# A change to a kernel

A Trainium2 kernel in raw Bass. Each change is traced through the code before it is run; then its result is given, and at the end why.

## The inputs

From the reference program:

~~~python
D_MODEL = 1024
BATCH = 1
SEQ = 1024
DEPTH = 2
DEC_BATCH = 8
DEC_SEQ = 16
PAST_LEN = 256
CHUNK = 64
HGRN_BLOCK = 16
N_AB = (DEPTH + 1) // 2
N_C = DEPTH // 2
H_A = 8
HD_A = 64
W_A = H_A * HD_A
LORA_W = 64
LORA_A = 64
LORA_G = 128
A_COLS = 3 * W_A + LORA_W + LORA_A + LORA_G
A_SPLITS = (W_A, 2 * W_A, 3 * W_A, 3 * W_A + LORA_W, 3 * W_A + LORA_W + LORA_A)
LNX_EPS = 64e-5
H_B = 16
HD_B = 64
W_B = H_B * HD_B
G_B = 2
N_B = 128
CONV_W = 4
XBC = W_B + 2 * G_B * N_B
B_COLS = W_B + XBC + H_B
IN_AB = A_COLS + B_COLS
MIX_AB = W_A + W_B
H_C = 8
DK_C = 128
DV_C = 128
W_C = H_C * DK_C
IN_C = 4 * W_C
D_FF = -(-8 * D_MODEL // (3 * 256)) * 256
kernel_name = 'rwkv7_mamba2_hgrn2_streaming_encoder_step'
~~~

The reference program's inputs, by name, type and shape:

~~~text
x_prompt: float32 [1, 1024, 1024]
x_sample: float32 [8, 16, 1024]
state_rwkv: float32 [8, 1, 8, 64, 64]
state_rwkv_shift: float32 [8, 1, 1792]
state_ssm: float32 [8, 1, 16, 64, 128]
state_conv: float32 [8, 1, 3, 1536]
state_hgrn: float32 [8, 1, 8, 128, 128]
c_prompt: float32 [1, 1024]
c_sample: float32 [8, 1024]
norm_mix_w: float32 [2, 1024]
norm_ffn_w: float32 [2, 1024]
norm_out_w: float32 [1024]
ada_w: float32 [2, 1024, 6144]
ada_b: float32 [2, 6144]
w_in_ab: float32 [1, 1024, 4368]
w_out_ab: float32 [1, 1536, 1024]
mu_a: float32 [1, 1792]
w0: float32 [1, 512]
w2: float32 [1, 64, 512]
a0: float32 [1, 512]
a2: float32 [1, 64, 512]
g2: float32 [1, 128, 512]
k_k: float32 [1, 512]
k_a: float32 [1, 512]
r_k: float32 [1, 8, 64]
lnx_w: float32 [1, 512]
lnx_b: float32 [1, 512]
conv_w: float32 [1, 4, 1536]
conv_b: float32 [1, 1536]
dt_bias: float32 [1, 16]
a_log: float32 [1, 16]
d_skip: float32 [1, 16]
norm_b_w: float32 [1, 1024]
w_in_c: float32 [1, 1024, 4096]
w_out_c: float32 [1, 1024, 1024]
lb_param: float32 [1, 1024]
norm_c_w: float32 [1, 1024]
w_gate: float32 [2, 1024, 2816]
w_up: float32 [2, 1024, 2816]
w_down: float32 [2, 2816, 1024]
~~~

## The kernel

This version passes the check below. Parts that the changes do not touch are left out, as marked.

~~~python
import math
from contextlib import ExitStack, contextmanager
import concourse.bass as bass
from concourse import mybir
F32 = mybir.dt.float32
F32R = mybir.dt.float32r
ACT = mybir.ActivationFunctionType
ALU = mybir.AluOpType
ds = bass.ds
P = 128
D = 1024
KD = D // P
TP = 1024
NS, LS = 8, 16
T = TP + NS * LS
# ... lines 16 to 18 left out
CH = 384
NCH = T // CH
# ... lines 21 to 26 left out
KACT = 12
# ... lines 28 to 42 left out
HALO = 3
# ... lines 44 to 268 left out
        ins = nc.tensor.matmul(out[32 * u:32 * u + SEQS, :], g.scT[:, k, :], w[:, u * GW:(u + 1) * GW],
                               start=(k == 0), stop=(k == KD - 1))
# ... lines 271 to 286 left out
    at = quad * 16
# ... lines 288 to 292 left out
    at = ROW_A["norm_ffn_w" if which else "norm_mix_w"] + layer * KD
# ... lines 294 to 363 left out
class Norm:
    def __init__(self, nc, g, ph, ring, layer, which, sq, tail=True, room=None):
# ... lines 366 to 369 left out
        self.rstd = ph.sb("rstd", [P, T])
        self.bias = ph.sb("bias", [P, 2, SHIFTS])
        (self.hi_done, self.ready, self.ms_step, self.samples_ready, self.sq_done, self.summed,
         self.ln_done, self.rstd_done, self.taken) = ph.sems(
            "hi_done ready ms_step samples_ready norm_sq summed ln_done rstd_done taken")
    def sums(self, pe, chunks):
        for c in chunks:
            if c == 0 and self.tail:
                pe.wait_ge(self.sq_done, 1)
            if c == 2:
                pe.wait_ge(self.ln_done, 1)
            parts = (self.g.sumsq, self.sq) if self.tail else (self.g.sumsq,)
            for x in parts:
                ins = self.nc.tensor.matmul(self.ring.acc[:, c % 2, 3, 0:CH], self.g.ones[:, :],
                                            x[:, c * CH:(c + 1) * CH], start=x is parts[0], stop=x is parts[-1])
            ins.then_inc(self.summed, 1)
    def first_tiles(self, pe, shift_products=None, shift_turn=None, shift_taken=None):
        ring, g = self.ring, self.g
        lo, hi = range(KD // 2), range(KD // 2, KD)
        def columns(k, low):
            pe.wait_ge(self.ready if low else self.hi_done, k + 1)
        def products(u, ks, chunks, before=None):
# ... lines 392 to 412 left out
    def scalar(self, act, shift_rows=None):
# ... lines 414 to 418 left out
        if self.tail:
            nc.scalar.activation(self.sq, g.xT[:, KD - 1, :], ACT.Square).then_inc(self.sq_done, 1)
# ... lines 421 to 426 left out
        act.wait_ge(self.ln_done, NCH)
        nc.scalar.activation(self.rstd[:, :], self.rstd[:, :], ACT.Exp, scale=-0.5).then_inc(self.rstd_done, 1)
    def vector(self, dve, meanwhile=None):
        nc, g = self.nc, self.g
        self.ring.first_half_low(dve, KD)
        for k in range(KD):
            dve.wait_ge(self.hi_done, k + 1)
            nc.vector.scalar_tensor_tensor(g.hL[:, k, 0:TP], g.xT[:, k, 0:TP], self.sc[:, k, 0:1],
                                           g.hH[:, k, 0:TP].bitcast(F32), ALU.mult, ALU.subtract
                                           ).then_inc(self.ready, 1)
        if meanwhile:
            meanwhile()
        dve.wait_ge(self.rstd_done, 1)
# ... lines 440 to 451 left out
        for at, n in shifts:
# ... lines 453 to 456 left out
        for at, n in shifts:
# ... lines 458 to 461 left out
        nc, acc = self.nc, self.ring.acc
# ... lines 463 to 472 left out
    def take(self, dve, s, u, out, rows=P):
        self.normed(dve, s, u, ((out[:, 0:T].rearrange("p (c n) -> p c n", n=CH), 0, NCH, 0, CH, None),), rows)
        self.nc.vector.tensor_scalar(out[:, 0:TP], out[:, 0:TP], self.bias[0:rows, u, 0:1], None, ALU.add)
        return self.shift_samples(out[:, TP:T].rearrange("p (s t) -> p s t", t=LS), u, rows).then_inc(self.taken, 1)
class Ring:
# ... lines 478 to 482 left out
        self.acc = ph.ps("acc", [P, 2, 4, BANK])
        names = ph.sems("raw_in0 raw_in1 hi_half0 hi_half1 split0 split1 mult0 mult1 used0 used1 held half_split0 half_split1")
        self.raw_in, self.hi_half, self.split, self.mult, self.used = (names[i:i + 2] for i in range(0, 10, 2))
        self.held, self.half_split = names[10], names[11:]
    def load(self, sp, s, u, kt, src, at, cols=P):
        if is_zero(s) and u == 0:
            return
        at = reg(sp, at)
# ... lines 491 to 504 left out
    def split_step(self, pool, s, u, kt, cols=P, by_half=False, others=False):
# ... lines 506 to 511 left out
        pool.sem_inc(self.held, 1)
        if not is_zero(s):
            pool.wait_ge(self.mult[u], s)
            pool.sem_inc(self.held, 1)
# ... lines 516 to 530 left out
    def multiply(self, pe, s, u, kt, xH, xL, before=None, rows=P, wide=False, by_half=False, ks=None, passed=None):
# ... lines 532 to 543 left out
        ins = self.products(u, kt, ks, range(NCH), xH, xL, parts if before or by_half else None, rows, wide, passed)
        if ks[-1] == kt - 1:
            ins.then_inc(self.mult[u], 1)
    def products(self, u, kt, ks, chunks, xH, xL, before=None, rows=P, wide=False, passed=None):
# ... lines 548 to 563 left out
        for k in ks:
# ... lines 565 to 568 left out
            if passed and k != ks[-1]:
                ins.then_inc(passed, 1)
# ... lines 571 to 588 left out
def project_gates(nc, g, weights):
# ... lines 590 to 600 left out
    with Phase(nc, "in_c") as ph:
        first_out, room = ph.sb("out", [P, T]), ph.sb("out_room", [P, HALF * CH])
        out = (first_out[:, :], room[:, 0:T])
        room2 = ph.sb("room2", [P, HALF * CH])
# ... lines 605 to 608 left out
        sums = g.sums
# ... lines 610 to 622 left out
        def _(sp):
# ... lines 624 to 630 left out
            def park(j):
                for k in range(j * parks, (j + 1) * parks):
                    sp.dma_start(g.hidden[k * P:(k + 1) * P, :], g.xT[:, k, :]).then_inc(parked, 16)
# ... lines 634 to 665 left out
        def _(pool):
# ... lines 667 to 698 left out
            def sums_of_pair(j):
                i = j - half - 1
                if i == 0:
                    pool.wait_ge(parked, 16 * KD)
                    pool.wait_ge(m.near1, j)
# ... lines 704 to 719 left out
        def _(act):
# ... lines 721 to 741 left out
            def take_u3(j):
                room_free(act, 1, j)
                m.take_u3(act, j)
            m.act_first(act)
            for j in range(1, n_pairs):
                i = j - 1
                if j > 1:
                    m.act_ahead(act, j)
                if kind(i, 0) == FORGET:
# ... lines 751 to 753 left out
                    take_u3(i)
                    softplus(i)
                    m.act_second(act, j)
                    def meanwhile():
                        keys_of(i)
# ... lines 759 to 765 stand in the diff
                        activate(i, 0)
                        take_u3(i)
                        m.act_second(act, j)
                    def meanwhile():
# ... lines 770 to 772 left out
            take_u3(n_pairs - 1)
            activate(n_pairs - 1, 1)
        @block.vector
        def _(dve):
            tt, stt = nc.vector.tensor_tensor, nc.vector.scalar_tensor_tensor
            def weigh(j):
                at = ROW_B["norm_c_w"] + head(j)
                dve.wait_ge(act_done[1], j + 1)
                nc.vector.tensor_scalar(out[1], out[1], g.colB[:, at:at + 1], None, ALU.mult).then_inc(weighted, 1)
# ... lines 782 to 788 left out
            def logs(j):
                if j > half:
                    dve.wait_ge(keys_stored, 16 * forgets(j))
                dve.wait_ge(log_ln, forgets(j + 1))
# ... lines 793 to 803 stand in the diff
                room_free(dve, 0, j)
                m.take_far(dve, j, 0)
                m.add_c11(dve, j)
                m.add_c12(dve, j)
                m.weigh1(dve, j)
                if kind(j, 0) == FORGET:
                    size(j)
                m.take2(dve, j)
                if kind(j, 0) == FORGET:
                    logs(j)
                m.take_far(dve, j, 1)
            weigh(n_pairs - 1)
def project_mixers(nc, g, A):
# ... lines 817 to 819 left out
    with Phase(nc, "in_ab") as ph:
        ring = Ring(nc, g, ph, KD)
        acc, mult, used = ring.acc, ring.mult, ring.used
        cols, work = g.cols, g.work
        out = ph.sb("out", [P, 2, T])
        norm = Norm(nc, g, ph, ring, 0, 0, None, tail=False, room=out[:, 0, :])
        (stored0, stored1, zeroed, whole, copied, mixed_, taken, shifted, tap, conv_done, silu_done, gate_done) = ph.sems(
            "stored0 stored1 zeroed whole copied mixed tails_taken shifted tap conv_done silu_done gate_done")
# ... lines 828 to 890 left out
        def _(act):
# ... lines 892 to 902 left out
            def halo(n):
                u, i = n % 2, order[n]
                if i >= 2:
                    act.wait_ge(taken, i - 1)
                before = seq(cols[:, u], HALO + TP)[:, :, 0:HALO]
# ... lines 908 to 928 left out
            for n in range(NAB):
# ... lines 930 to 932 left out
                if n in GATE:
# ... lines 934 to 936 left out
                    act.wait_ge(norm.taken, n - JZ + 1)
# ... lines 938 to 948 left out
            act.wait_ge(norm.taken, JX - JZ + 1)
# ... lines 950 to 953 left out
        def _(dve):
# ... lines 955 to 967 left out
            def take(n):
                u, i = n % 2, order[n]
                if i >= 2:
                    dve.wait_ge(taken, i - 1)
# ... lines 972 to 984 left out
            def tails(n):
                u = n % 2
                v = cols[:, u, TP:TP + SEQS * (HALO + LS)].rearrange("p (s c) -> p s c", c=HALO + LS)[:, :, 0:TAIL]
                nc.vector.tensor_copy(g.tails[:, n, :].rearrange("p (s c) -> p s c", c=TAIL), v).then_inc(taken, 1)
# ... lines 989 to 1031 left out
class GatedAdd:
# ... lines 1033 to 1036 left out
    def vector(self, dve, s, u, first, before, last):
        nc, g, acc, gate = self.nc, self.g, self.ring.acc, self.gate
# ... lines 1039 to 1047 left out
        if not (isinstance(turn, int) and before + turn < 2):
            dve.wait_ge(self.added, turn + (before - 1))
# ... lines 1050 to 1056 left out
        if last and turn != KD - 1:
            x = g.xT[:, ds(n, 1), :].rearrange("p o c -> p (o c)")
            dve.wait_ge(self.added, turn + (before + 1))
# ... lines 1060 to 1064 left out
def mixer_out(nc, g, weights, parts, gate, name, following, states_out, room=None, parked=None):
    kt = max(parts)
    with Phase(nc, name) as ph:
# ... lines 1068 to 1071 left out
        hi_done, lo_done, passed = ph.sems("hi_done lo_done passed")
# ... lines 1073 to 1078 left out
        def _(sp):
            for k0, n, first in table:
# ... lines 1081 to 1086 left out
                else:
                    for s in range(half):
                        load(s)
                        for k in (2 * s, 2 * s + 1):
                            sp.dma_start(g.xT[:, k, :], parked[k * P:(k + 1) * P, :]).then_inc(g.x_in[s], 16)
# ... lines 1092 to 1102 left out
        def _(pe):
            for k0, n, first in table:
                def before(k, low):
                    pe.wait_ge(lo_done if low else hi_done, k0 + k + 1)
# ... lines 1107 to 1113 left out
                else:
                    steps(pe, first + 1, half - 2, multiply)
                    ring.multiply(pe, first + half - 1, 0, n, aH, aL)
                    ring.multiply(pe, first + half - 1, 1, n, aH, aL, passed=passed)
        @block.scalar
        def _(act):
            for k0, n, first in table:
                for k in range(n):
                    if first:
                        act.wait_ge(*((passed, k + 1) if k < n - 1 else (ring.mult[1], first)))
# ... lines 1124 to 1153 left out
                    steps(dve, first + 1, half - 2, add_tiles)
                    add(first + half - 1, 0)
                    rests(*table[i + 1][:2])
                    add(first + half - 1, 1)
# ... lines 1158 to 1163 stand in the diff
        self.nc, self.g, self.N, self.out, self.tail, self.sq = nc, g, groups, (out1, out2), tail, room2[:, 0:T]
        self.first_in, self.first = g.first_in, 16 * g.firsts
        self.BH, self.BL = (ph.sb(n, [P, 7, HALF, CH], F32R) for n in ("BH", "BL"))
# ... lines 1167 to 1173 stand in the diff
        self.acc = ph.ps("acc", [P, 8, BANK])
        self.sc, self.sh = g.scale[:, layer, which, :, :], g.modcol(layer, 3 * which)
        self.A11, self.A12, self.A21, self.A22 = (
            g.raw[:, n, k * HALF:(k + 1) * HALF, :] for n in range(2) for k in range(2))
        (self.raw1_in, self.raw2_in, self.b_hi, self.t_hi, self.h_hi, self.b_lo, self.t_lo, self.h_lo, self.diff_half,
         self.diff_set, self.ms_step, self.samples_ready, self.sq_done, self.sums_mm, self.ln_done, self.rstd_done) = ph.sems(
            "raw1_in raw2_in b_hi t_hi h_hi b_lo t_lo h_lo diff_half "
            "diff_set ms_step samples_ready sq_done sums_mm ln_done rstd_done")
        self.a11_hi, self.a12_hi, self.s1_hi, self.s2_hi, self.s4_hi, self.a22_hi, self.s3_hi, self.a21_hi = ph.sems(
            "a11_hi a12_hi s1_hi s2_hi s4_hi a22_hi s3_hi a21_hi")
        self.a11_lo, self.a12_lo, self.s1_lo, self.s2_lo, self.s4_lo, self.a22_lo, self.s3_lo, self.a21_lo = ph.sems(
            "a11_lo a12_lo s1_lo s2_lo s4_lo a22_lo s3_lo a21_lo")
        self.s1_set, self.s2_set, self.s4_set, self.s3_set = ph.sems("s1_set s2_set s4_set s3_set")
        (self.p1_mm, self.p2_mm, self.p5_mm, self.p6_mm, self.p3_mm, self.p7_mm, self.p4_mm, self.far1a_mm, self.far1_mm,
         self.far2b_mm, self.far2_mm) = ph.sems("p1_mm p2_mm p5_mm p6_mm p3_mm p7_mm p4_mm far1a_mm far1_mm far2b_mm far2_mm")
        (self.p1_copied, self.u2_copied, self.u3_copied, self.c11_done, self.c12_half, self.c12_done, self.c22_done,
         self.c21_done, self.near1, self.near2, self.far1_out, self.far2_out, self.far1_added, self.far2_added) = ph.sems(
            "p1_copied u2_copied u3_copied c11_done c12_half c12_done c22_done "
            "c21_done near1 near2 far1_out far2_out far1_added far2_added")
    def load1(self, sp, j, src):
        if j == 0:
            return
        sp.wait_ge(self.s3_set, j)
        sp.dma_start(self.g.raw[:, 0], src).then_inc(self.raw1_in, 16)
    def load2(self, sp, j, src):
        if j:
            sp.wait_ge(self.s3_set, j)
            sp.wait_ge(self.a21_lo, j)
        sp.dma_start(self.g.raw[:, 1], src).then_inc(self.raw2_in, 16)
    def low(self, pool, slot, src, hi, n, lo):
        pool.wait_ge(hi, n)
        self.nc.gpsimd.tensor_tensor(self.WL[:, slot], src, self.WH[:, slot].bitcast(F32), ALU.subtract).then_inc(lo, 1)
    def sums(self, pool, j):
        tt, S = self.nc.gpsimd.tensor_tensor, self.S
        pool.wait_ge(self.raw2_in, 16 * (j + 1))
        if j:
            pool.wait_ge(self.s3_lo, j)
        tt(S[:, 0], self.A21, self.A22, ALU.add).then_inc(self.s1_set, 1)
        pool.wait_ge(self.s1_set, j + 1)
        if j:
            pool.wait_ge(self.s4_lo, j)
        tt(S[:, 1], S[:, 0], self.A11, ALU.subtract).then_inc(self.s2_set, 1)
    def differences(self, pool, j):
        tt, S = self.nc.gpsimd.tensor_tensor, self.S
        pool.wait_ge(self.s2_lo, j + 1)
        tt(S[:, 1], self.A12, S[:, 1], ALU.subtract).then_inc(self.s4_set, 1)
        pool.wait_ge(self.s1_lo, j + 1)
        tt(S[:, 0], self.A11, self.A21, ALU.subtract).then_inc(self.s3_set, 1)
    def samples_high(self, act):
        copy, at = self.nc.scalar.copy, CH - NS * LS
        act.wait_ge(self.ms_step, 1)
        copy(self.hH[:, :, at:CH], self.ms).then_inc(self.ms_step, 1)
# ... lines 1226 to 1243 stand in the diff
        low(pool, 2, self.A11, self.a11_hi, j + 1, self.a11_lo)
        if meanwhile:
            meanwhile()
        low(pool, 3, self.A12, self.a12_hi, j + 1, self.a12_lo)
        self.sums(pool, j)
        low(pool, 0, S[:, 0], self.s1_hi, j + 1, self.s1_lo)
        low(pool, 1, S[:, 1], self.s2_hi, j + 1, self.s2_lo)
        self.differences(pool, j)
        low(pool, 2, S[:, 1], self.s4_hi, j + 1, self.s4_lo)
        low(pool, 3, self.A22, self.a22_hi, j + 1, self.a22_lo)
        low(pool, 0, S[:, 0], self.s3_hi, j + 1, self.s3_lo)
        low(pool, 1, self.A21, self.a21_hi, j + 1, self.a21_lo)
    def product(self, slot, bank, x, start=True, stop=True, n=CH, before=None):
        for k in range(HALF):
            if before:
                before(k)
            for w, lows in ((self.WH, (0, 1)), (self.WL, (0,))):
                for low in lows:
                    ins = self.nc.tensor.matmul(self.acc[:, bank, 0:n], w[:, slot, k, :], x(low, k),
                                                start=start and k == 0 and w is self.WH and low == 0,
                                                stop=stop and k == HALF - 1 and w is self.WL, skip_group_check=True)
        return ins
    def mixed(self, slot, bank, which, **more):
        return self.product(slot, bank, lambda low, k: (self.BH, self.BL)[low][:, which, k, :], **more)
    def far(self, slot, bank, half, first, before=None):
        return self.product(slot, bank, lambda low, k: (self.hH, self.hL)[low][:, half * HALF + k, 0:CH + SHIFTS],
                            start=first, stop=not first, n=CH + SHIFTS, before=before)
    def token_sums(self, pe, c):
        if c == 0 and self.tail:
            pe.wait_ge(self.sq_done, 1)
        if c == 2:
            pe.wait_ge(self.ln_done, 1)
        parts = (self.g.sumsq, self.sq) if self.tail else (self.g.sumsq,)
        for x in parts:
            ins = self.nc.tensor.matmul(self.acc[:, BSUM + c % 2, 0:CH], self.g.ones[:, :], x[:, c * CH:(c + 1) * CH],
                                        start=x is parts[0], stop=x is parts[-1])
        ins.then_inc(self.sums_mm, 1)
# ... lines 1281 to 1311 stand in the diff
        pe.wait_ge(self.far1_out, j)
        far(2, BFAR1, 0, True).then_inc(self.far1a_mm, 1)
        pe.wait_ge(self.u3_copied, j)
        mixed(2, BX, B11, stop=False).then_inc(self.p1_mm, 1)
        pe.wait_ge(self.a12_lo, j + 1)
        far(3, BFAR1, 1, False).then_inc(self.far1_mm, 1)
        pe.wait_ge(self.c21_done, j)
        mixed(3, BY, B21).then_inc(self.p2_mm, 1)
        pe.wait_ge(self.s1_lo, j + 1)
        pe.wait_ge(self.c22_done, j)
        mixed(0, BZ, T1).then_inc(self.p5_mm, 1)
        pe.wait_ge(self.s2_lo, j + 1)
        pe.wait_ge(self.p1_copied, j + 1)
        mixed(1, BX, T2, start=False, stop=False).then_inc(self.p6_mm, 1)
        pe.wait_ge(self.s4_lo, j + 1)
        pe.wait_ge(self.c12_done, j)
        mixed(2, BV, B22).then_inc(self.p3_mm, 1)
        pe.wait_ge(self.a22_lo, j + 1)
        pe.wait_ge(self.far2_out, j)
        far(3, BFAR2, 1, True).then_inc(self.far2b_mm, 1)
        pe.wait_ge(self.s3_lo, j + 1)
        pe.wait_ge(self.u2_copied, j + 1)
        mixed(0, BX, T3, start=False).then_inc(self.p7_mm, 1)
        pe.wait_ge(self.c11_done, j + 1)
        mixed(3, BY, T4).then_inc(self.p4_mm, 1)
        pe.wait_ge(self.a21_lo, j + 1)
        far(1, BFAR2, 0, False).then_inc(self.far2_mm, 1)
    def high(self, slot, src, hi):
        self.nc.scalar.copy(self.WH[:, slot], src).then_inc(hi, 1)
    def scaled(self, out, src, k, signal):
        self.nc.scalar.activation(out, src, ACT.Copy, scale=self.sc[:, k, 0:1]).then_inc(signal, 1)
    def direct(self, which, half, c):
        for k in range(HALF):
            self.scaled(self.BH[:, which, k, :], self.g.xT[:, half * HALF + k, c * CH:(c + 1) * CH], half * HALF + k, self.b_hi)
# ... lines 1346 to 1352 stand in the diff
        self.nc.scalar.copy(self.out[0][:, 0:CH], self.acc[:, BX, 0:CH]).then_inc(self.p1_copied, 1)
    def take_u2(self, act, j):
        act.wait_ge(self.p6_mm, j + 1)
        self.nc.scalar.copy(self.out[0][:, CH:2 * CH], self.acc[:, BX, 0:CH]).then_inc(self.u2_copied, 1)
    def take_u3(self, act, j):
# ... lines 1358 to 1370 stand in the diff
            act.wait_ge(self.sums_mm, c + 1)
            nc.scalar.activation(self.rstd[:, c * CH:(c + 1) * CH], self.acc[:, BSUM + c % 2, 0:CH], ACT.Ln,
                                 bias=g.eps[:, 0:1], scale=1.0 / D).then_inc(self.ln_done, 1)
        act.wait_ge(self.first_in, self.first)
        high(2, self.A11, self.a11_hi)
# ... lines 1376 to 1418 stand in the diff
        self.high(2, self.A11, self.a11_hi)
    def act_second(self, act, j):
        act.wait_ge(self.p4_mm, j)
        act.wait_ge(self.far2b_mm, j)
        self.high(3, self.A12, self.a12_hi)
    def act_group(self, act, j, free1, after_s2=None):
        high, S = self.high, self.S
        act.wait_ge(self.p7_mm, j)
        act.wait_ge(self.s1_set, j + 1)
        high(0, S[:, 0], self.s1_hi)
        act.wait_ge(self.far2_mm, j)
        act.wait_ge(self.s2_set, j + 1)
        high(1, S[:, 1], self.s2_hi)
# ... lines 1432 to 1434 left out
        self.take_p1(act, j)
        act.wait_ge(self.s4_set, j + 1)
        high(2, S[:, 1], self.s4_hi)
        act.wait_ge(self.far1_mm, j + 1)
        act.wait_ge(self.p2_mm, j + 1)
        high(3, self.A22, self.a22_hi)
        act.wait_ge(self.p5_mm, j + 1)
        act.wait_ge(self.s3_set, j + 1)
        high(0, S[:, 0], self.s3_hi)
        self.take_u2(act, j)
        high(1, self.A21, self.a21_hi)
    def low_direct(self, dve, which, half, c, n):
        for k in range(HALF):
            dve.wait_ge(self.b_hi, n * HALF + k + 1)
            self.nc.vector.scalar_tensor_tensor(
                self.BL[:, which, k, :], self.g.xT[:, half * HALF + k, c * CH:(c + 1) * CH], self.sc[:, half * HALF + k, 0:1],
                self.BH[:, which, k, :].bitcast(F32), ALU.mult, ALU.subtract).then_inc(self.b_lo, 1)
    def low_of_difference(self, dve, which, n):
# ... lines 1453 to 1459 stand in the diff
            ins = self.nc.vector.scalar_tensor_tensor(
                room[:, k, :], self.g.xT[:, half * HALF + k, c * CH:(c + 1) * CH], self.sc[:, half * HALF + k, 0:1],
                room[:, k, :], ALU.mult, ALU.subtract)
# ... lines 1463 to 1473 stand in the diff
            ins = tt(self.hL[:, :, a:a + n], self.sh[:, :, 0:n], self.hH[:, :, a:a + n].bitcast(F32), ALU.subtract)
        ins.then_inc(self.samples_ready, 1)
        for k in range(KD):
            dve.wait_ge(self.h_hi, k + 1)
# ... lines 1478 to 1498 stand in the diff
        dve.wait_ge(self.p1_copied, j + 1)
        self.nc.vector.tensor_tensor(v, v, self.acc[:, BY, 0:CH], ALU.add).then_inc(self.c11_done, 1)
    def add_c12(self, dve, j):
        v, tt = self.out[0][:, CH:2 * CH], self.nc.vector.tensor_tensor
        dve.wait_ge(self.p5_mm, j + 1)
        dve.wait_ge(self.u2_copied, j + 1)
        tt(v, v, self.acc[:, BZ, 0:CH], ALU.add).then_inc(self.c12_half, 1)
        dve.wait_ge(self.p3_mm, j + 1)
        dve.wait_ge(self.c12_half, j + 1)
        tt(v, v, self.acc[:, BV, 0:CH], ALU.add).then_inc(self.c12_done, 1)
    def weigh1(self, dve, j):
        v = self.out[0][:, 0:2 * CH]
        dve.wait_ge(self.c12_done, j + 1)
        self.nc.vector.tensor_tensor(v, v, self.rstd[:, 0:2 * CH], ALU.mult).then_inc(self.near1, 1)
    def take2(self, dve, j):
        tt, out = self.nc.vector.tensor_tensor, self.out[1]
        dve.wait_ge(self.u3_copied, j + 1)
        tt(out[:, CH:2 * CH], out[:, 0:CH], self.acc[:, BZ, 0:CH], ALU.add).then_inc(self.c22_done, 1)
        dve.wait_ge(self.p4_mm, j + 1)
        tt(out[:, 0:CH], out[:, 0:CH], self.acc[:, BY, 0:CH], ALU.add).then_inc(self.c21_done, 1)
        dve.wait_ge(self.c21_done, j + 1)
        v = out[:, 0:2 * CH]
        tt(v, v, self.rstd[:, 0:2 * CH], ALU.mult).then_inc(self.near2, 1)
    def take_far(self, dve, j, n):
        tt, out, bank = self.nc.vector.tensor_tensor, self.out[n], (BFAR1, BFAR2)[n]
        out_done, bias = (self.far1_out, self.far2_out)[n], self.bias[:, n, :]
        dve.wait_ge((self.far1_mm, self.far2_mm)[n], j + 1)
        tt(out[:, 2 * CH:T], self.acc[:, bank, 0:CH], self.rstd[:, 2 * CH:T], ALU.mult)
        self.nc.vector.tensor_copy(bias, self.acc[:, bank, CH:CH + SHIFTS]).then_inc(out_done, 1)
        dve.wait_ge(out_done, j + 1)
        v = out[:, TP:T].rearrange("p (s t) -> p s t", t=LS)
        tt(v, v, bc(bias[:, 1:SEQS], 2, LS), ALU.add).then_inc((self.far1_added, self.far2_added)[n], 1)
def ffn(nc, g, A, layer, following=None):
# ... lines 1532 to 1536 left out
    with Phase(nc, f"ffn{layer}") as ph:
        gated, up_room = ph.sb("gated", [P, T]), ph.sb("up", [P, HALF * CH])
        up, sq_room = up_room[:, 0:T], ph.sb("sq", [P, HALF * CH])
        sq = sq_room[:, 0:T]
        m = Mixed(nc, g, ph, layer, 1, N, gated[:, :], up, up_room[:, :], sq_room[:, :])
        acc, bias, raw = m.acc, m.bias, g.raw
# ... lines 1543 to 1550 left out
        chunk = lambda c: slice(c * CH, (c + 1) * CH)
# ... lines 1552 to 1556 left out
        def hidden_part(t, p):
            at = p % 2 * 3 * HALF * CH
            return t[:, :, :, :].rearrange("p a k c -> p (a k c)")[:, at:at + parts[p] * T].rearrange("p (k c) -> p k c", c=T)
        @block.sync
        def _(sp):
            w_gate, w_up = (A[n][layer].rearrange("(k p) n -> p k n", p=P) for n in ("w_gate", "w_up"))
            down = A["w_down"][layer]
            def load_down(i):
                p, n = part_of(i)
                if i < 2:
                    sp.wait_ge((m.s3_set, m.a21_lo)[i], N)
                else:
                    sp.wait_ge(down_lo, i - 1)
                rows = down[first_k[p] * P:(first_k[p] + parts[p]) * P, n * P:(n + 1) * P]
# ... lines 1571 to 1577 stand in the diff
                sp.wait_ge(u_lo, max(k - 1, parts[0])) if k >= parts[0] else (sp.wait_ge(u_lo, k) if k else None)
                sp.dma_start(stage_of(k), g.hidden[k * P:(k + 1) * P, :]).then_inc(u_in[k % 2], 16)
            def store(j):
                sp.wait_ge(hidden_done, j + 1)
# ... lines 1582 to 1602 left out
        def _(pool):
# ... lines 1604 to 1606 left out
            released = (m.p3_mm, m.p4_mm, m.p7_mm, m.far2_mm)
# ... lines 1608 to 1620 left out
        def _(pe):
# ... lines 1622 to 1624 left out
            for i in range(n_down):
# ... lines 1626 to 1630 left out
                if i == 0:
                    pe.wait_ge(m.ln_done, NCH)
                    pe.wait_ge(m.c12_done, N)
                elif i == 1:
                    pe.wait_ge(m.u3_copied, N)
                    pe.wait_ge(m.c21_done, N)
                    pe.wait_ge(m.c22_done, N)
                else:
                    pe.wait_ge(down_used, i - 1)
                for k in range(kt):
                    if n == 0:
                        pe.wait_ge(u_lo, first_k[p] + k + 1)
                    for w, xs in ((m.WH, (uH, uL)), (m.WL, (uH,))):
                        for c in range(NCH):
# ... lines 1645 to 1650 left out
        def _(act):
            def silu(j):
                act.wait_ge(m.near1, j + 1)
# ... lines 1654 to 1656 left out
            def take_u3(j):
                if j:
                    act.wait_ge(stored, 16 * j)
                m.take_u3(act, j)
            def split_hidden(k):
                p = part_with[k]
                if p == 0:
                    act.wait_ge(m.p2_mm, N)
                elif p == 1:
                    act.wait_ge(m.p7_mm, N)
                else:
                    act.wait_ge(down_mm, KD * (p - 1))
                act.wait_ge(u_in[k % 2], 16 * (k // 2 + 1))
                nc.scalar.copy(hidden_part(m.BH, p)[:, k - first_k[p], :], stage_of(k)).then_inc(u_hi, 1)
            m.act_first(act)
            for j in range(1, N):
# ... lines 1673 to 1679 stand in the diff
                    silu(j - 1)
                    take_u3(j - 1)
                    m.act_second(act, j)
                m.act_group(act, j, lambda act, j: act.wait_ge(hidden_done, j))
            split_hidden(0)
            silu(N - 1)
            take_u3(N - 1)
# ... lines 1687 to 1689 left out
        def _(dve):
            tt, stt = nc.vector.tensor_tensor, nc.vector.scalar_tensor_tensor
            def multiply(j):
                dve.wait_ge(silu_done, j + 1)
                dve.wait_ge(m.near2, j + 1)
# ... lines 1695 to 1698 left out
            def low_hidden(k):
# ... lines 1700 to 1702 left out
                tt(hidden_part(m.BL, p)[:, at, :], stage_of(k), hidden_part(m.BH, p)[:, at, :].bitcast(F32), ALU.subtract
                   ).then_inc(u_lo, 1)
            def add_tile(i):
# ... lines 1706 to 1709 left out
                xs = g.xT[:, n, 0:two].rearrange("p (c n) -> p c n", n=CH)
                stt(xs, acc[:, pair:pair + 2, 0:CH], gate[:, n, 0:1], xs, ALU.mult, ALU.add)
                stt(g.xT[:, n, two:TP], acc[:, third, 0:TP - two], gate[:, n, 0:1], g.xT[:, n, two:TP], ALU.mult, ALU.add)
                if i >= 2:
                    dve.wait_ge(added, i - 1)
                if i == 0:
                    dve.wait_ge(m.s3_lo, N)
# ... lines 1717 to 1719 left out
                tt(g.xT[:, n, TP:T], g.xT[:, n, TP:T], tmp[:, u, :], ALU.add).then_inc(added, 1)
                if last and n < KD - 1:
                    dve.wait_ge(added, i + 1)
                    if n:
                        dve.wait_ge(sum_done, n)
                    tt(sq, g.xT[:, n, :], g.xT[:, n, :], ALU.mult).then_inc(squared, 1)
                    dve.wait_ge(squared, n + 1)
# ... lines 1727 to 1737 stand in the diff
                m.take_far(dve, j, 0)
                m.add_c11(dve, j)
                if j == N - 1:
                    low_hidden(0)
                m.add_c12(dve, j)
                m.weigh1(dve, j)
                m.take2(dve, j)
                m.take_far(dve, j, 1)
# ... lines 1746 to 1752 left out
def write_y(nc, g, weight, y_prompt, y_sample):
    with Phase(nc, "out") as ph:
# ... lines 1755 to 1758 left out
        rstd = ph.sb("rstd", [P, NT])
        ss = ph.ps("ss", [P, BANK])
        pt = ph.ps("pt", [P, BANKS, 2, BANK])
        w_in, sq_done, sum_done, summed, ln_done, rstd_done, turned, scaled = ph.sems(
            "w_in sq_done sum_done summed ln_done rstd_done turned scaled")
# ... lines 1764 to 1767 left out
        tile = lambda t: slice(t * P, (t + 1) * P)
        @block.scalar
        def _(act):
            nc.scalar.preload_act_table_set("natural_log_exp_and_others")
            act.wait_ge(summed, 1)
            nc.scalar.activation(rstd[:, :], ss[:, 0:NT], ACT.Ln, bias=g.eps[:, 0:1], scale=1.0 / D).then_inc(ln_done, 1)
            act.wait_ge(ln_done, 1)
            nc.scalar.activation(rstd[:, :], rstd[:, :], ACT.Exp, scale=-0.5).then_inc(rstd_done, 1)
# ... lines 1776 to 1793 left out
        def _(dve):
# ... lines 1795 to 1799 left out
            dve.wait_ge(rstd_done, 1)
            for t in range(NT):
# ... lines 1802 to 1804 left out
                nc.vector.scalar_tensor_tensor(rows[:, t % RING, :], pt[:, t % BANKS, :, :].rearrange("p a c -> p (a c)"),
                                               rstd[:, t:t + 1], w_row[:, :], ALU.mult, ALU.mult).then_inc(scaled, 1)
# ... lines 1807 to 1820 left out
    def at(self, n, k=None):
# ... lines 1822 to 1829 left out
    def wait(self, sem, n=1, k=None):
# ... lines 1831 to 1838 left out
def held(tn, waited, sem, n=1, k=None):
    tn.wait(sem, n, k)
    tn.eng.sem_inc(waited, 1)
# ... lines 1842 to 1844 left out
def rwkv_tiles(nc, g, A, S, S_samples):
    with Phase(nc, "rwkv") as ph:
        def arr(name):
            return ph.sb(name, [P, PAIRS, P])
        room = g.act[:, PAIRS:KACT, :].rearrange("p a b -> p (a b)")
# ... lines 1850 to 1889 left out
        bank = ph.ps("bank", [P, 8, BANK])
# ... lines 1891 to 2070 left out
        def _(pool):
# ... lines 2072 to 2090 left out
            pool.sem_inc(states_set, 1)
# ... lines 2092 to 2107 left out
            pool.sem_inc(states_set, 1)
# ... lines 2109 to 2298 left out
        def _(pe):
# ... lines 2300 to 2409 left out
            def turn_and_cross(t, level, prev, done):
                T = lambda q: pw[:, q, 2, :, :]
# ... lines 2412 to 2749 left out
        at = ({"start": 0, "end": NT, "whole": 2 * NT}[kind] + t) * HB
# ... lines 2751 to 2758 left out
        S, S_samples = keep("mb_S", [P, 2, WB]), keep("mb_S_samples", [P, NS, WB])
# ... lines 2760 to 2777 left out
    at = slice(HALO + t * P, HALO + (t + 1) * P)
    return g.pT[j0 * P:j1 * P, :].rearrange("(j p) c -> p j c", p=P)[:, :, at]
def mamba_tiles(nc, g, A, S, S_samples, decays, shared, xbc, zt, early, firsts, states_in, rwkv_out, ssm_out, following):
    with Phase(nc, "mamba") as ph:
# ... lines 2782 to 2800 left out
        bank = ph.ps("bank", [P, 8, BANK])
# ... lines 2802 to 2934 left out
        def _(dve):
# ... lines 2936 to 2961 left out
            def weigh(u):
                dve.wait_ge(xT, u + 1)
                if u:
                    dve.wait_ge(intra_mm, u)
                    dve.wait_ge(xde_done, u)
                for i in range(2):
                    ins = tt(xd[:, heads(i), :], by_head(bank[:, 4 + i, :]), bc(decays.tok[:, 0, u, heads(i)], 2, HDB),
                             ALU.mult)
                ins.then_inc(xd_done, 1)
# ... lines 2971 to 3061 left out
        def _(pe):
# ... lines 3063 to 3091 left out
            def turn_x(u):
# ... lines 3093 to 3097 left out
                ins.then_inc(xT, 1)
# ... lines 3099 to 3215 left out
def hgrn(nc, g, A, out_p, out_s, following):
    with Phase(nc, "hgrn") as ph:
# ... lines 3218 to 3221 left out
        late, far_room = g.late, ph.sb("far", [P, P])
        sums_r = ph.sb("sums", [P, 12, P], F32R)
# ... lines 3224 to 3226 left out
        S = arr("S", 2)
        room = g.act[:, HC:KACT, :].rearrange("p a b -> p (a b)")
# ... lines 3229 to 3235 left out
        far, mask_e = far_room[:, :], g.row_half
# ... lines 3237 to 3240 left out
        bank = ph.ps("bank", [P, 8, BANK])
# ... lines 3242 to 3402 left out
        def _(pool):
            nc.gpsimd.tensor_copy(sums_r[:, 0:11, :], g.sums).then_inc(sums_set, 1)
            nc.gpsimd.tensor_copy(sums_r[:, 11, :], g.sums[:, 2 + LEVELS.index(8), :]).then_inc(sums_set, 1)
            nc.gpsimd.memset(far, 1.0).then_inc(far_set, 1)
# ... lines 3407 to 3424 left out
        def _(dve):
# ... lines 3426 to 3485 left out
            def far_scores(t):
# ... lines 3487 to 3489 left out
                take(4, far).then_inc(att_far, 1)
# ... lines 3491 to 3757 left out
    g.xT = sb("xT", [P, KD, T])
# ... lines 3759 to 3780 left out
    g.before = sb("before", [P, P])
    g.notafter = sb("notafter", [P, P])
    g.after = sb("after", [P, P])
# ... lines 3784 to 3815 left out
        g.sums, g.late_first = (free[:, at:at + n * P].rearrange("p (j c) -> p j c", c=P)
                                for at, n in ((4 * T, 11), (4 * T + 11 * P, 2 * HC)))
# ... lines 3818 to 3868 left out
~~~

## The check

Each version is built for the chip and then run in the instruction-level simulator with its race detector on. The run must end, and the outputs must be finite and agree with the reference within bounds. A version can fail by a data race, a semaphore race, a deadlock, NaN or inf, wrong values, a read of memory that it has not written, or a refusal by the build. The simulator fills memory that was never written with NaN and refuses most reads of bytes that still belong to an earlier tile.

## Change 1, to the kernel above

~~~diff
--- before.py
+++ after.py
@@ -759,7 +759,6 @@
                         activate(i, 1)
                 else:
                     if j == 1:
-                        take_u3(0)
                         m.act_second(act, 1)
                         activate(0, 0)
                     else:
@@ -793,11 +792,6 @@
                 stt(keys, out[0], 0.0, log, ALU.max, ALU.add).then_inc(key_arg, 1)
                 stt(log, out[0], 0.0, log, ALU.min, ALU.subtract).then_inc(log_done, 1)
             m.dve_first(dve)
-            m.take_far(dve, 0, 0)
-            m.add_c12(dve, 0)
-            m.take_far(dve, 0, 1)
-            m.weigh1(dve, 0)
-            m.take2(dve, 0)
             for j in range(1, n_pairs):
                 if kind(j - 1, 1) == GATE:
                     weigh(j - 1)
@@ -1158,6 +1152,7 @@
 HALF = KD // 2
 SLOTS = 4
 B11, B21, T1, T2, B22, T3, T4 = range(7)
+B12 = T3
 BX, BY, BZ, BV, BFAR1, BFAR2, BSUM = range(7)
 class Mixed:
     def __init__(self, nc, g, ph, layer, which, groups, out1, out2, room, room2, tail=True):
@@ -1167,7 +1162,7 @@
         self.hH, self.hL = (ph.sb(n, [P, KD, CH + SHIFTS + 2], F32R) for n in ("hH", "hL"))
         self.WH, self.WL = (ph.sb(n, [P, SLOTS, HALF, P], F32R) for n in ("WH", "WL"))
         self.S = ph.sb("S", [P, 2, HALF, P])
-        self.diffs = [r.rearrange("p (k c) -> p k c", c=CH) for r in (room, room2)]
+        self.diffs = room2.rearrange("p (k c) -> p k c", c=CH)
         self.rstd = ph.sb("rstd", [P, T])
         self.ms = self.rstd[:, 0:KD * NS * LS].rearrange("p (k c) -> p k c", c=NS * LS)
         self.bias = ph.sb("bias", [P, 2, SHIFTS])
@@ -1226,18 +1221,21 @@
         for a, n in ((CH, SEQS), (CH + SEQS, SHIFTS - SEQS)):
             copy(self.hH[:, :, a:a + n], self.sh[:, :, 0:n]).then_inc(self.ms_step, 1)
     def pool_first(self, pool):
-        low, S = self.low, self.S
+        low = self.low
         pool.wait_ge(self.first_in, self.first)
         low(pool, 2, self.A11, self.a11_hi, 1, self.a11_lo)
         low(pool, 3, self.A12, self.a12_hi, 1, self.a12_lo)
-        self.sums(pool, 0)
+        pool.wait_ge(self.raw2_in, 16)
+        low(pool, 1, self.A21, self.a21_hi, 1, self.a21_lo)
         low(pool, 0, self.A22, self.a22_hi, 1, self.a22_lo)
-        low(pool, 1, self.A21, self.a21_hi, 1, self.a21_lo)
-        low(pool, 2, S[:, 0], self.s1_hi, 1, self.s1_lo)
-        low(pool, 3, S[:, 1], self.s2_hi, 1, self.s2_lo)
-        self.differences(pool, 0)
-        low(pool, 2, S[:, 1], self.s4_hi, 1, self.s4_lo)
-        low(pool, 1, S[:, 0], self.s3_hi, 1, self.s3_lo)
+        pool.wait_ge(self.a11_lo, 1)
+        pool.wait_ge(self.a12_lo, 1)
+        pool.wait_ge(self.a21_lo, 1)
+        pool.wait_ge(self.a22_lo, 1)
+        pool.sem_inc(self.s3_set, 1)
+        for passed in (self.s1_set, self.s2_set, self.s4_set, self.s1_hi, self.s2_hi, self.s4_hi, self.s3_hi,
+                       self.s1_lo, self.s2_lo, self.s4_lo, self.s3_lo):
+            pool.sem_inc(passed, 1)
     def pool_group(self, pool, j, meanwhile=None):
         low, S = self.low, self.S
         pool.wait_ge(self.raw1_in, 16 * j)
@@ -1281,31 +1279,25 @@
     def pe_first(self, pe):
         mixed, far = self.mixed, self.far
         pe.wait_ge(self.a11_lo, 1)
-        mixed(2, BX, B11, stop=False, before=lambda k: pe.wait_ge(self.b_lo, k + 1)).then_inc(self.p1_mm, 1)
+        mixed(2, BX, B11, stop=False, before=lambda k: pe.wait_ge(self.b_lo, k + 1)).then_inc(self.far1a_mm, 1)
         pe.wait_ge(self.a12_lo, 1)
-        mixed(3, BY, B21, before=lambda k: pe.wait_ge(self.b_lo, HALF + k + 1)).then_inc(self.p2_mm, 1)
+        mixed(3, BX, B21, start=False, before=lambda k: pe.wait_ge(self.b_lo, HALF + k + 1)).then_inc(self.p1_mm, 1)
+        pe.wait_ge(self.a21_lo, 1)
+        mixed(1, BY, B11, stop=False).then_inc(self.p5_mm, 1)
+        pe.wait_ge(self.a22_lo, 1)
+        mixed(0, BY, B21, start=False).then_inc(self.p2_mm, 1)
+        self.token_sums(pe, 0)
+        self.token_sums(pe, 1)
+        mixed(2, BZ, B12, stop=False, before=lambda k: pe.wait_ge(self.b_lo, 2 * HALF + k + 1))
+        mixed(3, BZ, B22, start=False, before=lambda k: pe.wait_ge(self.b_lo, 3 * HALF + k + 1)).then_inc(self.p6_mm, 1)
+        self.token_sums(pe, 2)
+        mixed(1, BV, B12, stop=False).then_inc(self.p7_mm, 1)
+        mixed(0, BV, B22, start=False).then_inc(self.p4_mm, 1)
         pe.wait_ge(self.samples_ready, 1)
-        far(2, BFAR1, 0, True, before=lambda k: pe.wait_ge(self.h_lo, k + 1)).then_inc(self.far1a_mm, 1)
+        far(2, BFAR1, 0, True, before=lambda k: pe.wait_ge(self.h_lo, k + 1)).then_inc(self.p3_mm, 1)
         far(3, BFAR1, 1, False, before=lambda k: pe.wait_ge(self.h_lo, HALF + k + 1)).then_inc(self.far1_mm, 1)
-        pe.wait_ge(self.a22_lo, 1)
         far(0, BFAR2, 1, True).then_inc(self.far2b_mm, 1)
-        pe.wait_ge(self.a21_lo, 1)
         far(1, BFAR2, 0, False).then_inc(self.far2_mm, 1)
-        self.token_sums(pe, 0)
-        pe.wait_ge(self.s1_lo, 1)
-        mixed(2, BZ, T1, before=lambda k: pe.wait_ge(self.t_lo, k // 2 + 1)).then_inc(self.p5_mm, 1)
-        self.token_sums(pe, 1)
-        self.token_sums(pe, 2)
-        pe.wait_ge(self.s2_lo, 1)
-        pe.wait_ge(self.p1_copied, 1)
-        mixed(3, BX, T2, start=False, stop=False, before=lambda k: pe.wait_ge(self.t_lo, 3 + k // 2)).then_inc(self.p6_mm, 1)
-        pe.wait_ge(self.s4_lo, 1)
-        mixed(2, BV, B22, before=lambda k: pe.wait_ge(self.b_lo, 2 * HALF + k + 1)).then_inc(self.p3_mm, 1)
-        pe.wait_ge(self.c11_done, 1)
-        mixed(0, BY, T4, before=lambda k: pe.wait_ge(self.t_lo, 5 + k // 2)).then_inc(self.p4_mm, 1)
-        pe.wait_ge(self.s3_lo, 1)
-        pe.wait_ge(self.u2_copied, 1)
-        mixed(1, BX, T3, start=False, before=lambda k: pe.wait_ge(self.t_lo, 7 + k // 2)).then_inc(self.p7_mm, 1)
     def pe_group(self, pe, j):
         mixed, far = self.mixed, self.far
         pe.wait_ge(self.a11_lo, j + 1)
@@ -1346,7 +1338,7 @@
     def of_difference(self, act, which, n):
         act.wait_ge(self.diff_set, n + 1)
         for h in range(2):
-            self.nc.scalar.copy(self.BH[:, which, 2 * h:2 * h + 2, :], self.diffs[which == T3][:, 2 * h:2 * h + 2, :]
+            self.nc.scalar.copy(self.BH[:, which, 2 * h:2 * h + 2, :], self.diffs[:, 2 * h:2 * h + 2, :]
                                 ).then_inc(self.t_hi, 1)
     def take_p1(self, act, j):
         act.wait_ge(self.p1_mm, j + 1)
@@ -1358,13 +1350,13 @@
         act.wait_ge(self.p7_mm, j + 1)
         self.nc.scalar.copy(self.out[1][:, 0:CH], self.acc[:, BX, 0:CH]).then_inc(self.u3_copied, 1)
     def act_first(self, act):
-        nc, g, high, S = self.nc, self.g, self.high, self.S
+        nc, g, high = self.nc, self.g, self.high
         def far_high(first):
             for k in range(first, first + HALF):
                 self.scaled(self.hH[:, k, 0:TP - 2 * CH], g.xT[:, k, 2 * CH:TP], k, self.h_hi)
-        def weigh(n, c):
+        def weigh(c):
             for k in range(HALF):
-                ins = nc.scalar.activation(self.diffs[n][:, k, :], g.xT[:, k, c * CH:(c + 1) * CH], ACT.Copy,
+                ins = nc.scalar.activation(self.diffs[:, k, :], g.xT[:, k, c * CH:(c + 1) * CH], ACT.Copy,
                                            scale=self.sc[:, k, 0:1])
             ins.then_inc(self.diff_half, 1)
         def log_sum(c):
@@ -1376,43 +1368,31 @@
         high(3, self.A12, self.a12_hi)
         self.direct(B11, 0, 0)
         self.direct(B21, 1, 0)
-        self.samples_high(act)
-        far_high(0)
         act.wait_ge(self.raw2_in, 16)
+        high(1, self.A21, self.a21_hi)
         high(0, self.A22, self.a22_hi)
-        high(1, self.A21, self.a21_hi)
-        far_high(HALF)
-        weigh(0, 0)
-        self.take_p1(act, 0)
+        self.direct(B12, 0, 1)
         self.direct(B22, 1, 1)
         if self.tail:
             nc.scalar.activation(self.sq, g.xT[:, KD - 1, :], ACT.Square).then_inc(self.sq_done, 1)
-        self.of_difference(act, T1, 0)
-        act.wait_ge(self.s1_set, 1)
-        act.wait_ge(self.far1a_mm, 1)
-        high(2, S[:, 0], self.s1_hi)
-        act.wait_ge(self.s2_set, 1)
-        act.wait_ge(self.far1_mm, 1)
-        high(3, S[:, 1], self.s2_hi)
+        self.samples_high(act)
+        far_high(0)
+        far_high(HALF)
         act.wait_ge(self.samples_ready, 1)
         log_sum(0)
-        self.of_difference(act, T2, 1)
-        act.wait_ge(self.p5_mm, 1)
-        act.wait_ge(self.s4_set, 1)
-        high(2, S[:, 1], self.s4_hi)
-        act.wait_ge(self.sums_mm, NCH)
-        weigh(1, 1)
-        self.take_u2(act, 0)
-        self.of_difference(act, T4, 2)
         log_sum(1)
-        act.wait_ge(self.far2_mm, 1)
-        act.wait_ge(self.s3_set, 1)
-        high(1, S[:, 0], self.s3_hi)
-        self.act_ahead(act, 1)
-        self.of_difference(act, T3, 3)
         log_sum(2)
         act.wait_ge(self.ln_done, NCH)
         nc.scalar.activation(self.rstd[:, :], self.rstd[:, :], ACT.Exp, scale=-0.5).then_inc(self.rstd_done, 1)
+        weigh(0)
+        self.of_difference(act, T1, 0)
+        self.of_difference(act, T2, 1)
+        self.of_difference(act, T4, 2)
+        act.wait_ge(self.t_lo, 6)
+        weigh(1)
+        self.act_ahead(act, 1)
+        act.wait_ge(self.p7_mm, 1)
+        self.of_difference(act, T3, 3)
     def act_ahead(self, act, j):
         act.wait_ge(self.raw1_in, 16 * j)
         act.wait_ge(self.p3_mm, j)
@@ -1453,7 +1433,7 @@
         for h in range(2):
             dve.wait_ge(self.t_hi, 2 * n + h + 1)
             self.nc.vector.tensor_tensor(
-                self.BL[:, which, 2 * h:2 * h + 2, :], self.diffs[which == T3][:, 2 * h:2 * h + 2, :],
+                self.BL[:, which, 2 * h:2 * h + 2, :], self.diffs[:, 2 * h:2 * h + 2, :],
                 self.BH[:, which, 2 * h:2 * h + 2, :].bitcast(F32), ALU.subtract).then_inc(self.t_lo, 1)
     def minus_diff(self, room, half, c):
         for k in range(HALF):
@@ -1463,11 +1443,13 @@
         ins.then_inc(self.diff_set, 1)
     def dve_first(self, dve):
         tt, ms, at = self.nc.vector.tensor_tensor, self.ms, CH - NS * LS
-        diff, diff2 = self.diffs
+        diff = self.diffs
         tt(ms.rearrange("p k (s t) -> p k s t", t=LS), self.g.xT[:, :, TP:T].rearrange("p k (s t) -> p k s t", t=LS),
            bc(self.sc[:, :, 1:SEQS], 3, LS), ALU.mult).then_inc(self.ms_step, 1)
         self.low_direct(dve, B11, 0, 0, 0)
         self.low_direct(dve, B21, 1, 0, 1)
+        self.low_direct(dve, B12, 0, 1, 2)
+        self.low_direct(dve, B22, 1, 1, 3)
         dve.wait_ge(self.ms_step, 4)
         tt(self.hL[:, :, at:CH], ms, self.hH[:, :, at:CH].bitcast(F32), ALU.subtract)
         for a, n in ((CH, SEQS), (CH + SEQS, SHIFTS - SEQS)):
@@ -1478,21 +1460,37 @@
             self.nc.vector.scalar_tensor_tensor(
                 self.hL[:, k, 0:TP - 2 * CH], self.g.xT[:, k, 2 * CH:TP], self.sc[:, k, 0:1],
                 self.hH[:, k, 0:TP - 2 * CH].bitcast(F32), ALU.mult, ALU.subtract).then_inc(self.h_lo, 1)
+        for passed in (self.p1_copied, self.u2_copied, self.c11_done, self.c12_half):
+            dve.sem_inc(passed, 1)
         dve.wait_ge(self.diff_half, 1)
         self.minus_diff(diff, 0, 1)
-        self.low_direct(dve, B22, 1, 1, 2)
+        dve.wait_ge(self.rstd_done, 1)
+        self.take_block(dve, 0, 0, BX, self.p1_mm, self.u3_copied)
         self.low_of_difference(dve, T1, 0)
         dve.wait_ge(self.t_lo, 2)
         self.minus_diff(diff, 1, 1)
-        self.add_c11(dve, 0)
+        self.take_block(dve, 1, 0, BY, self.p2_mm, self.c21_done)
+        self.take_block(dve, 0, 1, BZ, self.p6_mm, self.c22_done)
+        dve.wait_ge(self.u3_copied, 1)
+        dve.wait_ge(self.c22_done, 1)
+        dve.sem_inc(self.near1, 1)
         self.low_of_difference(dve, T2, 1)
         dve.wait_ge(self.t_lo, 4)
         self.minus_diff(diff, 1, 0)
+        self.take_block(dve, 1, 1, BV, self.p4_mm, self.c12_done)
+        dve.wait_ge(self.c21_done, 1)
+        dve.wait_ge(self.c12_done, 1)
+        dve.sem_inc(self.near2, 1)
+        self.low_of_difference(dve, T4, 2)
+        self.take_far(dve, 0, 0)
         dve.wait_ge(self.diff_half, 2)
-        self.minus_diff(diff2, 1, 1)
-        self.low_of_difference(dve, T4, 2)
+        self.minus_diff(diff, 1, 1)
+        self.take_far(dve, 0, 1)
         self.low_of_difference(dve, T3, 3)
-        dve.wait_ge(self.rstd_done, 1)
+    def take_block(self, dve, u, c, bank, ready, taken):
+        at = slice(c * CH, (c + 1) * CH)
+        dve.wait_ge(ready, 1)
+        self.nc.vector.tensor_tensor(self.out[u][:, at], self.acc[:, bank, 0:CH], self.rstd[:, at], ALU.mult).then_inc(taken, 1)
     def add_c11(self, dve, j):
         v = self.out[0][:, 0:CH]
         dve.wait_ge(self.p2_mm, j + 1)
@@ -1571,7 +1569,7 @@
                 sp.dma_start(raw[:, i % 2, 0:parts[p], :], rows.rearrange("(k p) n -> p k n", p=P)).then_inc(down_in[i % 2], 16)
             def load_hidden(k):
                 if k < parts[0]:
-                    sp.wait_ge(m.sums_mm, NCH)
+                    sp.wait_ge(m.t_lo, 8)
                     sp.wait_ge(stored, 16 * (k + 1))
                 else:
                     sp.wait_ge(stored, 16 * N)
@@ -1673,7 +1671,6 @@
                 if j > 1:
                     m.act_ahead(act, j)
                 if j == 1:
-                    take_u3(0)
                     m.act_second(act, 1)
                     silu(0)
                 else:
@@ -1727,11 +1724,6 @@
                     tt(g.sumsq[:, :], g.sumsq[:, :], sq, ALU.add).then_inc(sum_done, 1)
             m.dve_first(dve)
             nc.vector.memset(g.sumsq[:, :], 0.0)
-            m.take_far(dve, 0, 0)
-            m.add_c12(dve, 0)
-            m.take_far(dve, 0, 1)
-            m.weigh1(dve, 0)
-            m.take2(dve, 0)
             multiply(0)
             for j in range(1, N):
                 dve.wait_ge(hidden_done, j)
~~~

### Trace

1. The diff, hunk by hunk.
 - project_gates act and dve: `take_u3(0)` and five DVE calls for group 0 go (far, c12, far, weigh1, take2).
 - `B12 = T3`: alias of BH/BL index 6.
 - `self.diffs`: one view of room2 instead of two rooms.
 - pool_first: no S sums; lows of A11, A12, A21, A22 in slots 2, 3, 1, 0; twelve semaphores stepped by `sem_inc`.
 - pe_first: eight plain block products into BX, BY, BZ, BV, then far products.
 - of_difference, low_of_difference: single diffs.
 - act_first: reordered; T operands come after rstd.
 - dve_first: take_block, sem_incs, far takes.
 - ffn: load_hidden waits `t_lo` 8; take_u3(0) and five DVE calls go.

2. Arithmetic. BX gets A11·B11 + A12·B21, columns 0:CH of out[0]. BY gets A21·B11 + A22·B21, columns 0:CH of out[1]. BZ gets A11·B12 + A12·B22, BV gets A21·B12 + A22·B22. take_block uses (0,0,BX), (1,0,BY), (0,1,BZ), (1,1,BV), times rstd, matching weigh1 and take2. direct(B12, 0, 1) is half 0, chunk 1, and B22 is half 1, chunk 1. Slots are 2=A11, 3=A12, 1=A21, 0=A22 and far2 uses slot 0 with half 1, slot 1 with half 0. Values agree.

3. PSUM flags. `start` is true only for the first matmul of the first product and `stop` for the last of the second. Each bank holds one group at a time, so the Trainium skill's rule that `first_mm` clears a whole bank × quadrant hurts nothing here.

4. Semaphore totals after group 0, each needed at 1. p1_mm, p2_mm, p3_mm, p4_mm, p5_mm, p6_mm, p7_mm, far1a, far1, far2b, far2: one each in pe_first. p1_copied, u2_copied, c11_done, c12_half: DVE sem_inc. u3_copied, c21_done, c22_done, c12_done: take_block. near1, near2: sem_inc. far*_out and far*_added: take_far. a11..a22 hi and lo: one each. s1..s4 set, hi, lo: pool sem_inc. b_hi: 4 directs × 4 = 16; low_direct n=0..3 waits up to 16. t_hi 8, t_lo 8. sums_mm 3, ln_done 3. diff_half 2, diff_set 4. All counts fit.

5. Are the pool sem_incs ordered with later increments on other engines? s1_hi is next incremented by Act in act_group, after `s1_set` ≥ j+1 = 2, which Pool's own sums(1) raises, later than its sem_inc. S4_hi and s3_hi follow s4_set and s3_set at 2; s2_hi follows s2_set at 2. s1_lo and the rest are Pool's own and follow in queue order. p1_copied's next increment on Act is take_p1(1), which waits p1_mm ≥ 2, from pe_group after `u3_copied` ≥ 1, which DVE raises after those sem_incs. u2_copied follows p6_mm at 2. U3_copied's Act take_u3(1) needs p7_mm ≥ 2. Single holders at a time.

6. Do `sem_inc`s fire before the work they stand for? The Trainium skill says a sequencer increment follows dispatch only. Pool waits a11_lo, a12_lo, a21_lo, a22_lo before s3_set, so completion is proven there. near1 waits u3_copied and c22_done; near2 waits c21_done and c12_done. The four early DVE incs: does anything read them as data? p1_copied, u2_copied, c11_done at 1 gate only group 0 code that is gone, or j ≥ 1 waits at j+1 = 2, apart from `c11_done` in other left-out lines.

7. WH slot reuse. act_ahead(1) writes WH slot 2 after p3_mm ≥ 1: the first far product on slot 2 is the last user of slot 2, and PE is in order, so BX, BZ and far1a uses are done. WL slot 2 by Pool waits a11_hi ≥ 2. act_second writes slot 3 after p4_mm and far2b ≥ 1, later than far1 on slot 3. act_group(1) writes slot 0 after p7_mm ≥ 1 and s1_set ≥ 2. The last reader of slot 0 is far2b, issued after p7_mm. Act ran act_second(1) earlier, which waits far2b_mm ≥ 1, so slot 0 is free. Slot 1 waits far2_mm.
 Pool's low for WL slot 0 waits s1_hi ≥ 2, hence follows. Slot 2's previous low reader: the first far product on slot 2 with WL, covered by p3_mm.

8. raw overwrite. load1(1) and load2(1) wait s3_set ≥ 1 and a21_lo ≥ 1. Do Act's copies and Pool's lows precede? Each low waits its hi, and all four lows are awaited before s3_set. Covered.

9. BH index 6, B12 = T3. of_difference(T3) overwrites BH after Act's wait `p7_mm` ≥ 1, the last B12 reader's product is p7 (slot 1, BV), which reads BH and BL. BL[T3] is written after t_hi 7, which follows. But p7_mm increments at the end of that product, and the `(WH, (0,1)), (WL,(0,))` loop is within. Closed. B_hi increments for T3 do not occur.

10. diffs reuse with one room. Act weigh(0) writes room2; earlier use of room2: sq, squared by Act when tail, read by token_sums. weigh(0) comes after `ln_done` ≥ NCH, which follows sums_mm 3. Closed. DVE minus_diff(…,0,1) after diff_half 1: in place, diff = B12 part − room. Does T1 hold B12 − ... as before? In the old code weigh(0,0), minus_diff(diff,0,1) made T1, then T2, T4 in the same order; unchanged. T3 used diff2: weigh(1,1) then minus_diff(diff2,1,1); now diff after t_lo ≥ 6 and diff_half 2. of_difference's Act reads precede in Act order, and t_lo 6 follows t_hi 6; DVE's reads done by t_lo. Closed.
 The diff_set counts: minus_diff calls 1 to 4, of_difference n=0..3. Closed. minus_diff for T2 waits t_lo 2, T4 waits t_lo 4: those reads are done.

11. Deadlock. Act for T1 waits diff_set 1, given by DVE after diff_half 1. DVE then waits rstd_done, already issued by Act before weigh(0). take_block waits p1, p2, p6, p4: PE needs b_lo up to 16 from DVE, which precedes. PE's far waits samples_ready and h_lo; Act far_high precedes. PE token_sums(2) waits `ln_done` ≥ 1, from Act log_sum(0), which follows `samples_ready` ≥ 1. samples_ready comes from DVE after ms_step 4 (Act samples_high) and low_directs, needing b_hi 16, issued earlier by Act. Does any PE step before token_sums(2) wait on Act's later work? a21_lo, a22_lo need Act's a21_hi, a22_hi; earlier. Closed. p4 is before far. DVE take_far(0,0) waits far1_mm: fine. Act's act_ahead(1) waits raw1_in 16, loaded after s3_set 1, and p3_mm. Act then awaits p7_mm. No cycle.

12. `ms` aliases rstd: rstd[:, 0:KD·128=1024]. log_sum(0) writes rstd after samples_ready ≥ 1, i.e. after DVE's last read of ms, and samples_high is Act's own earlier read. ms_step waits as before. Closed.

13. out buffers. The old room was a second out space: out[1] in project_gates is `room[:, 0:T]`, in ffn `up_room`. With diffs only in room2, out[1] is free from the start. out[0] too. take_block for bank BX reads PSUM while PE writes other banks; BX next written by PE in pe_group after u3_copied ≥ 1: DVE's take of BX. BY waits c21_done ≥ 1: take of BY. BZ waits c22_done ≥ 1. BV waits c12_done ≥ 1. BFAR1 waits far1_out, BFAR2 far2_out. Each matches its reader.

14. ACT's take_p1(1) writes out[0][:, 0:CH] under free1 and near1 gating as for later groups. silu(0) waits near1 ≥ 1. In place reading of out[0] by far columns: does anything wait far1_added for group 0? DVE's sem_inc of near1 now fires before take_far(dve, 0, 0). In the old order, far taken first, then weigh1 raised near1; near2 was raised by take2 after take_far(0,1). silu(j) waits `near1`, the rest of that body (lines 1654 to 1656) being left out, as is the rest of activate. DVE's `multiply(0)` waits near2, and its next lines are left out. In the loop, take_far(j,1) comes after take2, so near2 alone never covered far2 in later groups; and take_far(j,0) comes before weigh1, which could have been relied on. far1_added and far2_added exist as semaphores raised per group; no printed line waits on them, so their waits must sit in the left-out lines, which for far2 are needed already in every later group. Hence the far1 one is most likely the companion wait.

15. load_hidden's `t_lo` ≥ 8 replaces sums_mm: the stage lies in a place free after the diffs, whose last reader is low_of_difference T3, giving t_lo 8. T_lo is incremented only by DVE. Closed. hidden_part of BH for p 0 waits p2_mm ≥ N, p 1 p7_mm ≥ N, later than first-group uses for N > 1.

16. memset of g.sumsq in ffn follows dve_first: PE's last reading, token_sums(2), precedes `rstd_done`, which DVE waited. Closed. take_far's rstd read is after rstd_done. project_gates' `sums_of_pair` waits near1 ≥ j in left-out surroundings. `released = (m.p3_mm, m.p4_mm, m.p7_mm, m.far2_mm)` concerns N.

17. Forecast: every printed wait closes. The riskiest new access is the reading of out[0]'s far columns after near1, raised before take_far(0, 0); silu's left-out wait on far1_added decides it. Next is the T3 overwrite of B12, closed by `act.wait_ge(self.p7_mm, 1)`. A pass is the likelier result, a data race the main alternative.

Verdict before the run: it passes the check (chance of passing: 70 in 100).

### Result

The version failed with a data race.

~~~text
RaceCondition: Single-core race (core 0)
READ(in_c_BL) without proper synchronization with prior op WRITE(in_c_BL) which is DVE instruction #1827, but this READ is only synchronized with DVE instructions through #1826.
Prior Instruction I-25855 : DVE TensorTensor wait:S[in_c_t_hi]>=7 out=[dt.float32r@in_c_BL_set+7680:[[10752, 128], [1, 768]]] in=[dt.float32@in_c_room2_set:[[1536, 128], [1, 768]], dt.float32@in_c_BH_set+7680:[[10752, 128], [1, 768]]] op=AluOpType.subtract  update:S[in_c_t_lo]++1
Current Instruction I-22951 :  PE Matmult out=[dt.float32@in_c_acc_set:[[4096, 128], [1, 384]]] in=[dt.float32r@in_c_BL_set+7680:[[10752, 128], [1, 384]], dt.float32r@in_c_WH_set:[[2048, 128], [1, 128]]] start_tensor_calc=False stop_tensor_calc=False tile_size=(128, 128) tile_position=(0, 0) 
~~~

## Trying a fix

The message pairs a PE read of `in_c_BL+7680` with DVE instruction #1827, the write waiting `t_hi` >= 7; PE is ordered only through #1826. 7680 = 5·4·384, so this is `T3`, first half: DVE's `low_of_difference(dve, T3, 3)` against `mixed(0, BX, T3, start=False)` in `pe_group`. The change removed `pe_first`'s T products and with them every PE wait on `t_lo`. In `pe_group(1)`, `far1_out` >= 1 covers `T1`, `T2` and `T4`, written before `take_far(dve, 0, 0)`. The `T3` lows follow `take_far(dve, 0, 1)`, so `far2_out` >= 1 misses them. A repair must order all `T3` lows before that product. A wait at the product itself leaves PE's earlier work and the order on DVE as the change set them.

~~~diff
--- before.py
+++ after.py
@@ -1324,4 +1324,5 @@
         pe.wait_ge(self.s3_lo, j + 1)
         pe.wait_ge(self.u2_copied, j + 1)
+        pe.wait_ge(self.t_lo, 8)
         mixed(0, BX, T3, start=False).then_inc(self.p7_mm, 1)
         pe.wait_ge(self.c11_done, j + 1)
~~~

Four calls of `low_of_difference` give `t_lo` exactly 8, so the wait covers both halves of `BL[T3]`, and `BH[T3]` through `t_hi`. Later groups pass it at once. No cycle: the `T3` work needs only `p7_mm` >= 1, `far2_mm` >= 1 and the group 1 load, all independent of this product. The remaining risk is an access in `ffn` or in left-out lines that relied on the old order before `near1` or `near2`; a pass is likelier. Chance of passing: 82 in 100.

The patched version passed the check.

The pass confirms that the race is gone and that no deadlock follows; the patched version was not run on a chip. The patch cures the fault. The try's "must order all `T3` lows before that product" is stricter than needed: a wait for `7 + k // 2` before each `k`, as the old product had, would also order each tile's lows before their read. The forecast's "needs only" is too narrow: `act_ahead` also waits `p3_mm`, and `dve_first`'s takes wait `p1_mm`, `p2_mm`, `p6_mm`, `p4_mm` and `far1_mm`; `pe_first` raises all of them.

## Why change 1 failed

The rule is that a read on one engine must be ordered by a wait whose increment comes with the completion of the write on the other, or later; the Trainium skill calls the engines independent and unsynced access to the same memory a real hazard. Before the change `pe_first` was the first reader and waited `7 + k // 2` on `t_lo`, so 8 by its last T3 tile. On a chip the product could read B12's stale lows; how often was not measured.

The trace in hindsight. Step 13 went through `pe_group(1)` for banks only, and step 1 recorded `pe_first`'s hunk without the deleted `before=lambda k: pe.wait_ge(self.t_lo, ...)` waits. Step 9 came to the very buffer and concluded "BL[T3] is written after t_hi 7, which follows." It checked the overwrite against the old B12 readers and never against the next reader. The printed lines of `pe_group` and the end of `dve_first` were enough to see that no printed wait of PE covers the write; left-out lines, likely those round `free1` in `act_group`, could still have ordered it, and the message shows that in `in_c` they do not.

Steps 1 and 9 also give T3 as index 6; `B11, B21, T1, T2, B22, T3, T4 = range(7)` makes it 5. Step 8 gives `load1` a wait on `a21_lo` that `load2` has and `load1` has not; the `s3_set` wait covers `load1` all the same. Step 17's "every printed wait closes" looks at the waits that are there and passes over those that the change took away. The risk it ranked first, near1 raised before `take_far(dve, 0, 0)`, is untouched by the patched version, which passed, so the run shows no fault there.

To carry over. When a change moves the first read of a buffer, as here from a prologue into the steady loop, list the waits deleted with the old read and find, for each producer's last write, a wait on the new reader's engine that can pass only once that write has completed, directly or through an engine that has itself waited for it. A semaphore raised just before that write on the same engine does not cover it.
